# A change to a kernel

A Trainium2 kernel in raw Bass. Each change is traced through the code before it is run; then its result is given, and at the end why.

## The inputs

From the reference program:

~~~python
D_MODEL = 1024
BATCH = 1
SEQ = 256
DEPTH = 1
DEC_BATCH = 8
DEC_SEQ = 8
PAST_LEN = 2048
PAGE_SIZE = 128
LRU_WIDTH = D_MODEL
LRU_HEADS = 16
LRU_BLOCK = LRU_WIDTH // LRU_HEADS
LRU_C = 8.0
CONV_A_WIDTH = 4
SC_WIDTH = D_MODEL
CONV_B_WIDTH = 3
IN_WIDTH = 2 * LRU_WIDTH + 3 * SC_WIDTH + 2 * D_MODEL
N_EXPERTS = 32
TOP_K = 4
D_FF = D_MODEL
SWIGLU_LIMIT = 7.0
SWIGLU_ALPHA = 1.702
MOE_BLOCK = 128
LN_EPS = 1e-5
DEEPNORM_ALPHA = (2.0 * DEPTH) ** 0.25
DEEPNORM_BETA = (8.0 * DEPTH) ** -0.25
kernel_name = "hawk_shortconv_moe_deepnorm_step"
_drawn_inputs = setup_inputs
def setup_inputs(seed: int = 0) -> dict:
    key = jax.random.key(seed)
    ks = jax.random.split(key, 26)
    nrm = lambda k, shape, scale: scale * jax.random.normal(k, shape, jnp.float32)
    u = jax.random.uniform(ks[9], (DEPTH, LRU_WIDTH), jnp.float32, 0.9, 0.999)
    a0 = u ** (1.0 / LRU_C)
    lru_lambda = jnp.log(a0) - jnp.log1p(-a0)
    return {
        "x_prompt": nrm(ks[0], (BATCH, SEQ, D_MODEL), 1.0),
        "x_sample": nrm(ks[1], (DEC_BATCH, DEC_SEQ, D_MODEL), 1.0),
        "state_rglru_h": nrm(ks[2], (DEPTH, DEC_BATCH, LRU_WIDTH), 0.5),
        "state_rglru_conv": nrm(ks[3], (DEPTH, DEC_BATCH, CONV_A_WIDTH - 1, LRU_WIDTH), 1.0),
        "state_shortconv": nrm(ks[4], (DEPTH, DEC_BATCH, CONV_B_WIDTH - 1, SC_WIDTH), 1.0),
        "w_in": nrm(ks[5], (DEPTH, D_MODEL, IN_WIDTH), D_MODEL ** -0.5),
        "b_in": nrm(ks[6], (DEPTH, IN_WIDTH), 0.02),
        "conv_a_w": nrm(ks[7], (DEPTH, CONV_A_WIDTH, LRU_WIDTH), CONV_A_WIDTH ** -0.5),
        "conv_a_b": nrm(ks[8], (DEPTH, LRU_WIDTH), 0.02),
        "lru_wa": nrm(ks[10], (DEPTH, LRU_HEADS, LRU_BLOCK, LRU_BLOCK), LRU_BLOCK ** -0.5),
        "lru_ba": nrm(ks[11], (DEPTH, LRU_WIDTH), 0.02),
        "lru_wx": nrm(ks[12], (DEPTH, LRU_HEADS, LRU_BLOCK, LRU_BLOCK), LRU_BLOCK ** -0.5),
        "lru_bx": nrm(ks[13], (DEPTH, LRU_WIDTH), 0.02),
        "lru_lambda": lru_lambda,
        "conv_b_w": nrm(ks[14], (DEPTH, CONV_B_WIDTH, SC_WIDTH), CONV_B_WIDTH ** -0.5),
        "w_out": nrm(ks[15], (DEPTH, D_MODEL, D_MODEL), DEEPNORM_BETA * D_MODEL ** -0.5),
        "ln1_g": 1.0 + nrm(ks[16], (DEPTH, D_MODEL), 0.02),
        "ln1_b": nrm(ks[17], (DEPTH, D_MODEL), 0.02),
        "router_w": nrm(ks[18], (DEPTH, D_MODEL, N_EXPERTS), D_MODEL ** -0.5),
        "router_b": nrm(ks[19], (DEPTH, N_EXPERTS), 0.01),
        "w_gu": nrm(ks[20], (DEPTH, N_EXPERTS, D_MODEL, 2 * D_FF), D_MODEL ** -0.5),
        "b_gu": nrm(ks[21], (DEPTH, N_EXPERTS, 2 * D_FF), 0.02),
        "w_down": nrm(ks[22], (DEPTH, N_EXPERTS, D_FF, D_MODEL), DEEPNORM_BETA * D_FF ** -0.5),
        "b_down": nrm(ks[23], (DEPTH, N_EXPERTS, D_MODEL), 0.02),
        "ln2_g": 1.0 + nrm(ks[24], (DEPTH, D_MODEL), 0.02),
        "ln2_b": nrm(ks[25], (DEPTH, D_MODEL), 0.02),
    }
def setup_inputs(seed=0):
    import zlib
    import numpy as np
    out = dict(_drawn_inputs(seed))
    spreads = {}
    factors = {'lru_ba': 8.0,
     'lru_bx': 7.129,
     'router_b': 3.084,
     'b_gu': 8.0,
     'b_down': 6.379,
     'ln2_g': 2.85,
     'ln2_b': 2.807}
    for name, (base, spread) in spreads.items():
        noise = np.random.default_rng([zlib.crc32(name.encode()), seed]).standard_normal(out[name].shape)
        drawn = base * np.exp(spread * noise) if base else spread * noise
        out[name] = __import__('jax').numpy.asarray(drawn.astype(out[name].dtype))
    for name, factor in factors.items():
        out[name] = (out[name] * factor).astype(out[name].dtype)
    return out
~~~

## The kernel

This version passes the check below. Parts that the changes do not touch are left out, as marked.

~~~python
from contextlib import ExitStack
import concourse.bass as bass
from concourse import mybir
P = 128
D = 1024
KC = D // P
SEQ, DB, DS = 256, 8, 8
NS = DB * DS
T = SEQ + NS
TILES = [(0, P), (P, P), (2 * P, NS)]
IN_W = 7 * D
NP = 7 * KC
RING = 4
SLOTS, UNITS = 11, 6
HALVED = (0, 1, 2, 4, 10)
SLOT_OF = (2, 0, 1, 4, 3, 5, 6, 7, 8, 9, 10)
FREED, SPLIT = SLOTS, SLOTS + 4
WIDE = 4 * D
# ... lines 19 to 21 left out
NE, TOPK, FF = 32, 4, 1024
ROWS = 64
MAX_EXTRA = T * TOPK // ROWS
NB = (T + ROWS - 1) // ROWS
HALF = 512
ALPHA = 2.0 ** 0.25
EPS = 1e-5
LIMIT, SW_ALPHA = 7.0, 1.702
XA, GA, BG, CG, V, MA, MB = range(7)
ORDER = [XA, CG, V, GA, BG, MA, MB]
CAW, CAB, LBA, LBX, LAM, CBW, BIN = 0, 32, 40, 48, 56, 64, 88
# ... lines 33 to 43 left out
T_ORDER = (2, 0, 1)
XT_BANK = {2: 5, 0: 0, 1: 2}
LG_BANK = {2: 4, 0: 5, 1: 0}
EARLY = {4: 2, 5: 3, 6: 0, 7: 1}
# ... lines 48 to 51 left out
        self.eng, self.sem, self.n, self.off = eng, sem, 0, 0
# ... lines 53 to 56 left out
def hybrid_layer(nc, x_prompt, x_sample, state_h, state_conv, state_sc, w_in, b_in, conv_a_w,
# ... lines 58 to 62 left out
    with ctx:
        def sb(name, shape, dt=F32):
            return ctx.enter_context(nc.sbuf_tensor(name, shape, dt))
        def sem(name):
            return ctx.enter_context(nc.semaphore(name))
# ... lines 68 to 70 left out
        slot = 4 * WIDE
# ... lines 72 to 75 left out
        def place(name, shape, offset, dt=F32):
            return nc.alloc_sbuf_tensor_at(name, shape, dt, offset=base + offset)
# ... lines 78 to 89 left out
        bias_raw = place("bias_raw", [P, 3 * HALF], 2 * slot)[:, :]
        dat = [0]
        def in_dsm(n):
            dat[0] += n
            assert dat[0] <= 2 * D
# ... lines 95 to 104 left out
        x_tok = place("x_tok", [P, 3, D], XT)
        x1 = place("x1", [P, 3, D], X1)
        y_acc = x_tok
        wab = x1[:, 0:2, :].rearrange("p a (c n) -> p a c n", c=KC)
        st_rows = x1[:, 2, :]
        x_hi = place("x_hi", [P, KC, T], 6 * slot, F32R)
        x_lo = place("x_lo", [P, KC, T], 6 * slot + 10 * D, F32R)
        ln_b = place("ln_b", [P, D], 7 * slot)[:, :]
        ln_g = place("ln_g", [P, D], 7 * slot + 4 * D)[:, :]
        mixT = place("mixT", [P, KC, T], MID)
        xT = place("xT", [P, KC, T], MID)
        so_rows = x1[NS:NS + 54, 2, :]
        bias4 = small_tile("bias4", [P, 3, HALF], F32R)
        onehot = small_tile("onehot", [P, 3, ROWS])
        posT4 = small_tile("posT4", [P, T], F32R)
        ident = small_tile("ident", [P, P])
        onehotT = small_tile("onehotT", [P, 2, T], F32R)
        upper = place("upper", [P, P], at[0] - 8 * T)
        ones = place("ones", [P, P], at[0] - 8 * T + 4 * P)
        rb = place("rb", [P, 2 * NE], at[0] - 8 * T + 8 * P)
        upper_r = place("upper_r", [P, P], at[0] - 8 * T + 8 * P + 8 * NE, F32R)
        ones_r = place("ones_r", [P, P], at[0] - 8 * T + 12 * P + 8 * NE, F32R)
        iota = small_tile("iota", [P, ROWS])[:, :]
        rw = small_tile("rw", [P, KC, NE])
        esel4 = place("esel4", [P, 2, 2, ROWS], at[0] - 4 * KC * NE, F32R)
        posm = small_tile("posm", [P, 3, NE])
        stat = place("stat", [P, 3, 2, 6], at[0] - 4 * 3 * NE)
# ... lines 132 to 137 left out
        mv = small_tile("mv", [P, 3, 8])
# ... lines 139 to 141 left out
        PS = ctx.enter_context(nc.psum_tensor("PS", [P, 8, HALF], F32))
        tiles = place("tiles", [P, 12 * T + 2 * P], 5 * slot)
        bgt, cgt, vt, gel, tma, tmb, xc, tr, ti, rr, aa, sq = (tiles[:, i * T:(i + 1) * T] for i in range(12))
        wcur = tiles[:, 12 * T:12 * T + 2 * P].rearrange("p (a n) -> p a n", a=2)
# ... lines 146 to 149 left out
        def halves(ap):
            return ap.rearrange("p (a n) -> p a n", a=2)
        def pr(t):
            return t[:, 0:SEQ]
        def sm(t):
            return t[:, SEQ:T].rearrange("p (b s) -> p b s", b=DB)
        mid = place("mid", [P, MID_SIZE // 4], MID)
# ... lines 157 to 162 stand in the diff
        th = mid[:, 4 * HALF:5 * HALF]
        hT_f = th
        xgT = xgT_f.rearrange("p (j a r) -> p j a r", j=4, a=2)
        hT = hT_f.rearrange("p (j a r) -> p j a r", j=4, a=2)
        th_last = xg_sb
        hT_last = th_last.rearrange("p (j a r) -> p j a r", j=4, a=2)
        gm, up = PS[:, 0, :], PS[:, 1, :]
        pos4 = mid[:, 5 * HALF - 3 * P:5 * HALF].rearrange("p (t a h e) -> p t a h e", t=3, a=2, h=2)
        rat = [0]
        def route(n):
            rat[0] += n
            assert rat[0] <= D
# ... lines 175 to 178 left out
        mask = place("mask", [P, 3, NE], XT + 8 * D + 4 * (rat[0] - 96), F32R)
# ... lines 180 to 195 left out
        ln2_in = sem("ln2_in")
        last_in = [sem(f"last_in{h}") for h in range(4)]
        unit_in = [sem(f"unit_in{s}") for s in range(SLOTS)]
# ... lines 199 to 222 left out
        xg_half, tx_half, xgT_half = sem("xg_half"), sem("tx_half"), sem("xgT_half")
        xg_done, xg_ok, tx_done, xgT_ok = (sem(n) for n in ("xg_done", "xg_ok", "tx_done", "xgT_ok"))
        spread_done, ohT_ok = sem("spread_done"), sem("ohT_ok")
        used = sem("used")
        gm_ok, th_ok, h_ok, ht_done, hT_ok, yhi_ok, ylo_ok = (
            sem(n) for n in ("gm_ok", "th_ok", "h_ok", "ht_done", "hT_ok", "yhi_ok", "ylo_ok"))
# ... lines 229 to 240 stand in the diff
        out_hi = place("out_hi", [P, HALF_K, D], 10 * slot, F32R)
        out_lo = place("out_lo", [P, HALF_K, D], slot, F32R)
        out2_hi = place("out2_hi", [P, HALF_K, D], 9 * slot, F32R)
        out2_lo = place("out2_lo", [P, HALF_K, D], 8 * slot, F32R)
        def half_of(n, h):
            if n == 0:
# ... lines 247 to 249 left out
            return ring[:, 2 * SLOT_OF[n % SLOTS] + h, :]
        def rows_at(n):
            return [half_of(n, k // 2)[:, k % 2 * D:(k % 2 + 1) * D] for k in range(4)]
        mix_s = place("mix_s", [P, 2, 2, HALF_K, P], X1, F32R)
        mix2_hi = place("mix2_hi", [P, 2, HALF_K, P], 7 * slot + 8 * D, F32R)
        mix2_lo = place("mix2_lo", [P, KC, T], MID, F32R)
        def mix_of(t, ks=slice(0, HALF_K)):
            return mixT[:, ks, t * P:(t + 1) * P]
        ln2g, ln2b = half_of(UNITS * NE, 0)[:, 0:D], half_of(UNITS * NE, 0)[:, D:2 * D]
        squares = half_of(UNITS * NE, 1)[:, 0:D]
        total, mean, square, spread, root, inverse, newton = (mv[:, :, k] for k in range(7))
        def placed(n):
            e, u = n // UNITS, n % UNITS
            if e < NE - 2:
                return e, u
            n -= UNITS * (NE - 2)
            return (NE - 2 + n // 4, n % 4) if n < 8 else (NE - 2 + (n - 8) // 2, 4 + n % 2)
        def landed(n, it):
            twice = 2 if (n - UNITS * LOOP) % SLOTS < 2 * UNITS - SLOTS else 1
            return it * (16 * twice) + 16 * (n // SLOTS + 1 + (n % SLOTS in HALVED))
# ... lines 270 to 272 left out
        def _(sp):
            def load_piece(q):
                if q >= RING:
                    sp.wait_ge(lo_ok, q - RING + 1)
                col = ORDER[q % 7] * D + (q // 7) * P
# ... lines 278 to 285 left out
            def load_unit(n, e=None):
                k, src = rows_of_unit(n, e)
                h = 2 * SLOT_OF[n % SLOTS]
                sp.dma_start(ring[:, h:h + 2, :].rearrange("p h (j n) -> p (h j) n", j=k // 2), src)\
                  .then_inc(unit_in[n % SLOTS], 16)
# ... lines 291 to 298 left out
            rows = 0
            for src, n in ((conv_a_w, 32), (conv_a_b, 8), (lru_ba, 8), (lru_bx, 8), (lru_lambda, 8), (conv_b_w, 24)):
                v = src[0] if n > 8 else src
                sp.dma_start(vrows[rows:rows + n, 0, :], v.rearrange("a (c p) -> (a c) p", p=P)).then_inc(prm_in, 16)
                rows += n
# ... lines 304 to 314 left out
            def load_bias(a):
                for h in range(2):
                    rows = slice(64 * a + 32 * h, 64 * a + 32 * h + NE)
                    sp.dma_start(bias_raw[rows, 0:2 * HALF].rearrange("p (b n) -> p b n", b=2),
                                 b_gu[0].rearrange("e (b a n) -> a e b n", a=2, b=2)[a]).then_inc(bias_in, 16)
                    sp.dma_start(bias_raw[rows, 2 * HALF:3 * HALF],
                                 b_down[0, :, a * HALF:(a + 1) * HALF]).then_inc(bias_in, 16)
# ... lines 322 to 337 left out
            sp.dma_start(rb[:, 0:NE], router_b[0:1, :].to_broadcast([P, NE])).then_inc(misc_in, 16)
            sp.dma_start(ln_g, ln1_g[0:1, :].to_broadcast([P, D])).then_inc(ln_in, 16)
# ... lines 340 to 343 left out
            sp.dma_start(ln_b, ln1_b[0:1, :].to_broadcast([P, D])).then_inc(ln_in, 16)
# ... lines 345 to 364 left out
            for n in range(SLOTS, UNITS * (LOOP + 2)):
                sp.wait_ge(used, n - SLOTS + 1)
# ... lines 367 to 375 left out
            n_more = sp.value_load(pairs[0:1, 1:2], min_val=0, max_val=MAX_EXTRA // 2)
            with sp.If(n_loop > 1):
                with sp.Fori(1, n_loop) as it:
                    for s in range(2):
                        e = sp.value_load(items[0:1, 0, ds(2 * it + (s + 1), 1)], min_val=0, max_val=NE - 1)
                        for u in range(UNITS):
                            j = UNITS * s + u
                            before = (j - SLOTS if j >= SLOTS else
                                      j - 2 * UNITS if j >= 2 * UNITS - SLOTS else j + SLOTS - 2 * UNITS)
                            sp.wait_ge(used, it * (2 * UNITS) + (UNITS * LOOP + before + 1))
                            load_unit(UNITS * LOOP + j, e)
            for n in range(UNITS * (LOOP + 2), UNITS * NE - 2):
                sp.wait_ge(used, n_more * (2 * UNITS) + (n - SLOTS + 1))
                load_unit(n)
            for n in range(UNITS * NE - 2, UNITS * NE):
                sp.wait_ge(used, n_more * (2 * UNITS) + (n - SLOTS + 1))
                for h in range(2):
                    load_half(n, h).then_inc(last_in[n % 2 * 2 + h], 16)
# ... lines 394 to 405 stand in the diff
            pool.memset(upper[:, :], 1.0).then_inc(pool_own, 1)
            pool.memset(ones[:, :], 1.0).then_inc(const_ok, 1)
            pool.wait_ge(pool_own, 2)
            pool.affine_select(out=ident[:, :], in_=ident[:, :], compare_op=ALU.not_equal, fill=1.0,
                               base=0, pattern=[[-1, P]], channel_multiplier=1).then_inc(const_ok, 1)
            pool.affine_select(out=upper[:, :], in_=upper[:, :], compare_op=ALU.is_gt, fill=0.0,
                               base=0, pattern=[[1, P]], channel_multiplier=-1).then_inc(const_ok, 1)
# ... lines 413 to 419 left out
        def _(act):
            def split_high(q):
# ... lines 422 to 424 left out
                act.activation(w_hi[:, q % RING], raw[:, q % RING], ACT.Copy).then_inc(hi_ok, 1)
            act.dma_start(x_tok[0:NS, 2, :], x_sample.rearrange("b s d -> (b s) d")).then_inc(x_in[2], 16)
            for k in range(KC):
# ... lines 428 to 430 left out
                act.activation(x_hi[:, k, :], PS[:, k, 0:T], ACT.Copy).then_inc(proj_taken, 1)
# ... lines 432 to 434 left out
            act.activation(prm, PS[:, 6, 0:NPRM], ACT.Copy).then_inc(gates_taken, 1)
            act.wait_ge(st_turned, 1)
            act.activation(stT, PS[:, 7, 0:KC * 48].rearrange("p (k r) -> p k r", k=KC), ACT.Copy)\
# ... lines 438 to 440 left out
            act.activation(spt[:, 0, :], spt[:, 1, :], ACT.Exp, scale=-1.0).then_inc(prm_ok, 1)
            for q in range(NP):
                c, j = q // 7, q % 7
                m = ORDER[j]
                bias = prm[:, BIN + m * KC + c:BIN + m * KC + c + 1]
# ... lines 446 to 449 left out
                if q == 11:
                    act.wait_ge(bias_in, 128)
                    act.activation(bias4[:, :, :].rearrange("p b n -> p (b n)"), bias_raw, ACT.Copy)\
                       .then_inc(bias_hi, 1)
                if j == 3 and c in EARLY:
                    k = EARLY[c]
                    act.wait_ge(wout_in[k // 2], 16)
                    act.activation(out_hi[:, k, :], out_rows(k // 2)[:, k % 2, :], ACT.Copy).then_inc(outhi_ok, 1)
                if j == 4 and c == KC - 1:
                    act.wait_ge(wcur_ok, KC)
                    act.wait_ge(block_ok, HALF_K + 1)
                    for t in range(2):
                        act.activation(mix_s[:, t, 0], mix_of(t), ACT.Copy).then_inc(mixhi_ok, 1)
                act.wait_ge(proj_done, q + 1)
                ps = PS[:, j % 6, 0:T]
                if m == XA:
                    act.wait_ge(xa_free, c + 1)
                    act.activation(xa_p[:, 3:259], pr(ps), ACT.Identity, bias=bias)
                    act.activation(xa_s[:, :, 3:11], sm(ps), ACT.Identity, bias=bias).then_inc(proj_taken, 1)
                elif m in (CG, V, BG):
                    if m == CG and c > 0:
                        act.wait_ge(merged_ok, c)
                    act.activation({CG: cgt, V: vt, BG: bgt}[m], ps, ACT.Identity, bias=bias).then_inc(proj_taken, 1)
                elif m == GA:
                    act.activation(gel, ps, ACT.Gelu_apprx_tanh, bias=bias).then_inc(proj_taken, 1)
                else:
                    dst, o = (tma, c) if m == MA else (tmb, KC + c)
                    if m == MA:
                        act.wait_ge(block_ok, c + 1)
                    act.activation(dst, ps, ACT.Tanh, bias=bhalf[:, o:o + 1], scale=0.5).then_inc(proj_taken, 1)
                if j == 6:
# ... lines 481 to 486 left out
                    act.activation(tr, tr, ACT.Tanh, bias=sp2[:, c:c + 1], scale=sp2[:, c:c + 1]).then_inc(t_ok, 1)
                    act.wait_ge(t_ok, c + 1)
                    act.activation(sq, tr, ACT.Sqrt).then_inc(sq_ok, 1)
            def turned(q):
                t0, n = TILES[T_ORDER[q]]
# ... lines 492 to 497 left out
                act.activation(xT[:, :, t0:t0 + n], src, ACT.Copy).then_inc(x1T_ok, 1)
            for k in range(HALF_K):
                act.wait_ge(wout_in[2 + k // 2], 16)
                act.activation(out2_hi[:, k, :], out_rows(2 + k // 2)[:, k % 2, :], ACT.Copy).then_inc(out2hi_ok, 1)
            act.wait_ge(block_ok, KC + 1)
            for t in range(2):
                act.activation(mix2_hi[:, t], mix_of(t, slice(HALF_K, KC)), ACT.Copy).then_inc(mix2hi_ok, 1)
            act.wait_ge(wout_done, 1)
            act.activation(x1[0:NS, 2, HALF:D], PS[64:64 + NS, 4, :], ACT.Copy).then_inc(shifted, 1)
            for q, t in enumerate(T_ORDER):
                n = TILES[t][1]
                act.wait_ge(var_ok, q + 1)
                act.activation(mv[0:n, t, 3:4], mv[0:n, t, 2:3], ACT.Sqrt).then_inc(std_ok, 1)
# ... lines 511 to 513 left out
            t0, n = TILES[T_ORDER[2]]
            for h in range(2):
                act.wait_ge(x1_turned, 3 + h)
                act.activation(xT[:, 4 * h:4 * h + 4, t0:t0 + n],
                               PS[:, XT_BANK[T_ORDER[2]] + h, :].rearrange("p (k m) -> p k m", m=n), ACT.Copy)\
                   .then_inc(x1T_ok, 1)
            act.wait_ge(so_turned, 1)
            act.activation(so_rows.rearrange("r (a n) -> r a n", a=2), PS[0:54, 6:8, :], ACT.Copy)\
# ... lines 522 to 524 left out
            def take_xg(count):
                act.wait_ge(xg_done, count)
                act.activation(xg_sb, PS[:, XB, :], ACT.Copy).then_inc(xg_ok, 1)
            def take_xgT(count):
                act.wait_ge(tx_done, count)
                act.activation(xgT_f, PS[:, TB, :], ACT.Copy).then_inc(xgT_ok, 1)
            act.wait_ge(xg_done, 1)
            act.activation(xg_sb[:, 0:2 * P], PS[:, XB, 0:2 * P], ACT.Copy).then_inc(xg_half, 1)
            act.activation(xg_sb[:, 2 * P:], PS[:, XB, 2 * P:], ACT.Copy).then_inc(xg_ok, 1)
            act.wait_ge(tx_half, 1)
            act.activation(xgT_f[:, 0:2 * P], PS[:, TB, 0:2 * P], ACT.Copy).then_inc(xgT_half, 1)
            act.wait_ge(tx_done, 1)
            act.activation(xgT_f[:, 2 * P:], PS[:, 7, 2 * P:], ACT.Copy).then_inc(xgT_ok, 1)
            act.wait_ge(pos_turned, 1)
            act.activation(posT4[:, :], PS[:, 6, 0:T], ACT.Copy).then_inc(posT_ok, 1)
            act.wait_ge(so_ok, 1)
            row = 0
            for dst, n in ((h_prompt[0], 1), (h_sample[0], 8), (conv_prompt[0, 0], 3),
                           (conv_sample[0].rearrange("b j d -> (b j) d"), 24), (sc_prompt[0, 0], 2),
                           (sc_sample[0].rearrange("b j d -> (b j) d"), 16)):
                act.dma_start(dst, so_rows[row:row + n, :]).then_inc(so_out, 16)
                row += n
            def one_expert(i, it):
                act.wait_ge(gm_ok, 2 * it + (i + 1))
                act.activation(th, gm, ACT.Tanh, scale=SW_ALPHA / 2).then_inc(th_ok, 1)
# ... lines 550 to 552 left out
                act.activation(hT_f, PS[:, TB, :], ACT.Copy, scale=0.5).then_inc(hT_ok, 1)
                if i + 1 < NE:
                    take_xgT(2 * it + (rows_in(i) + 1))
                act.wait_ge(used, 2 * UNITS * it + UNITS * (i + 1))
                for a in range(2):
                    act.activation(y_rows(a, 0), PS[64 * a:64 * a + 64, XB, :], ACT.Copy).then_inc(yhi_ok, 1)
# ... lines 559 to 562 left out
            n_more = act.value_load(pairs[0:1, 1:2], min_val=0, max_val=MAX_EXTRA // 2)
# ... lines 564 to 566 left out
            take_xg(2 * n_more + rows_in(LOOP + 2))
            take_xgT(2 * n_more + rows_in(LOOP + 2))
            for i in range(LOOP + 2, NE - 2):
                one_expert(i, n_more)
            i, twice = NE - 1, 2 * n_more
            act.wait_ge(gm_ok, twice + i)
            act.activation(th, gm, ACT.Tanh, scale=SW_ALPHA / 2).then_inc(th_ok, 1)
            take_xg(twice + rows_in(i))
# ... lines 575 to 580 stand in the diff
            act.activation(th_last, PS[:, TB, :], ACT.Copy, scale=0.5).then_inc(hT_ok, 1)
            act.wait_ge(rg_ok, 2)
            for s, (missing, bank) in enumerate(((2, XB), (0, 1))):
                act.wait_ge(used, 2 * UNITS * n_more + (UNITS * NE - missing))
                for a in range(2):
                    rows = slice(64 * a, 64 * a + 64)
# ... lines 587 to 600 stand in the diff
            mm = pe.matmul
            def keep_warm(n, bank):
                for _ in range(n):
                    mm(PS[:, bank, :], ones_r[:, :], bias4[:, 0, :], start=True, stop=True)
            def keep_busy(n, bank):
                for _ in range(n):
                    mm(PS[:, bank, 0:P], ones[:, :], ones[:, :], start=True, stop=True)
# ... lines 608 to 610 left out
            def turn_tokens(t, k):
                t0, n = TILES[t]
                return pe.transpose(PS[:, k, t0:t0 + n], x_tok[0:n, t, k * P:(k + 1) * P], ident[0:n, 0:n])
# ... lines 614 to 621 left out
            def turn_rows():
                pe.wait_ge(prm_in, 112)
                pe.transpose(PS[:, 6, 0:BIN], vrows[0:BIN, 0, :], ident[0:BIN, 0:BIN])
                pe.transpose(PS[:, 6, BIN:NPRM], vrows[0:7 * KC, 1, :], ident[0:7 * KC, 0:7 * KC])\
                  .then_inc(prm_turned, 1)
                pe.wait_ge(st_in, 48)
                for k in range(KC):
                    last = pe.transpose(PS[:, 7, k * 48:(k + 1) * 48], st_rows[0:48, k * P:(k + 1) * P],
                                        ident[0:48, 0:48])
                last.then_inc(st_turned, 1)
            for q in range(NP):
# ... lines 633 to 636 left out
                for k in range(KC):
                    if q == 0:
                        pe.wait_ge(xlo_ok, k + 1)
                    for n, (w, x) in enumerate(((w_hi, x_hi), (w_hi, x_lo), (w_lo, x_hi))):
                        last = mm(PS[:, j % 6, 0:T], w[:, q % RING, k, :], x[:, k, :],
# ... lines 642 to 645 left out
                if j == 6:
# ... lines 647 to 649 left out
                    for a in range(2):
                        mm(PS[:, 6 + a, 0:T], wcur[:, a, :], xc, start=True, stop=True).then_inc(gates_done, 1)
            pe.wait_ge(proj_taken, KC + 7 * KC)
            def project(k):
                t0, n = TILES[2]
                for a in range(2):
                    last = mm(PS[64 * a:64 * a + n, 4, :], mixT[:, k, t0:t0 + n],
                              out_rows(k // 2)[:, k % 2, a * HALF:(a + 1) * HALF], start=(k == 0), stop=(k == KC - 1))
                return last
            def project_split(t, a, second, ks=range(HALF_K)):
                cols = slice(a * HALF, (a + 1) * HALF)
                for k in ks:
                    if second:
                        pe.wait_ge(out2lo_ok, k + 1)
                        x_hi2, x_lo2 = mix2_hi[:, t, k, :], mix2_lo[:, HALF_K + k, t * P:(t + 1) * P]
                        w_hi2, w_lo2 = out2_hi[:, k, cols], out2_lo[:, k, cols]
# ... lines 666 to 702 left out
            def logits(q):
                t = T_ORDER[q]
                t0, n = TILES[t]
# ... lines 706 to 734 left out
            mm(PS[:, 5, 2 * NE:3 * NE], ones_r[:, :], mask[:, 0, :], start=False, stop=True).then_inc(rank_done, 1)
# ... lines 736 to 766 left out
            def combine(t, par, bank):
                t0, n = TILES[t]
# ... lines 769 to 782 left out
            def unit(n, it):
                pe.wait_ge(unit_in[n % SLOTS], landed(n, it))
# ... lines 785 to 796 left out
            def one_expert(i, it):
# ... lines 798 to 810 left out
                for u in range(4):
# ... lines 812 to 822 left out
                    last.then_inc(used, 1)
# ... lines 824 to 834 left out
                if i > 0:
                    pe.wait_ge(c_taken, 6 * it + 3 * i)
# ... lines 837 to 852 left out
                if i > 0:
                    pe.wait_ge(c_taken, 6 * it + (3 * i + 1))
# ... lines 855 to 857 left out
                for u in range(2):
# ... lines 859 to 866 left out
                    last.then_inc(used, 1)
# ... lines 868 to 871 left out
            n_more = pe.value_load(pairs[0:1, 1:2], min_val=0, max_val=MAX_EXTRA // 2)
# ... lines 873 to 875 left out
            pe.wait_ge(ylo_ok, 2 * n_more + (LOOP + 2))
            gather(2 * n_more + rows_in(LOOP + 2))
            pe.wait_ge(xg_ok, 2 * n_more + rows_in(LOOP + 2))
            turn_x(xg_sb, tx_done)
            for i in range(LOOP + 2, NE - 2):
                one_expert(i, n_more)
            def gate_up(n):
                for u in range(4):
                    w = unit(n + u, n_more)
                    for j in range(2):
                        for b in range(2):
                            for a in range(2):
                                last = mm(PS[64 * a:64 * a + 64, b, :], xgT[:, 2 * (u % 2) + j, u // 2, :],
                                          w[2 * j + b][:, a * HALF:(a + 1) * HALF],
                                          start=False, stop=(u == 3 and j == 1))
                    last.then_inc(used, 1)
            def spread(s):
                mm(PS[:, TB, 0:T], chosen(s), posT4[:, :], start=True, stop=True).then_inc(spread_done, 1)
            def down(w, h, u, rows, bank):
                for j in rows:
                    for a in range(2):
                        last = mm(PS[64 * a:64 * a + 64, bank, :], h[:, j, u, :],
                                  w[j][:, a * HALF:(a + 1) * HALF], start=False, stop=(u == 1 and j == 3))
                return last
            i, n, twice = NE - 1, UNITS * (NE - 2), 2 * n_more
            pe.wait_ge(xgT_ok, twice + rows_in(i - 1))
            gate_up(n)
            spread(0)
# ... lines 904 to 907 left out
            pe.wait_ge(c_taken, 6 * n_more + 3 * (i - 1))
# ... lines 909 to 919 left out
            pe.wait_ge(c_taken, 6 * n_more + (3 * (i - 1) + 1))
# ... lines 921 to 923 left out
            spread(1)
            add_down_bias(0, XB)
            down(unit(n + 8, n_more), hT, 0, range(4), XB).then_inc(used, 1)
# ... lines 927 to 929 left out
            down(unit(n + 9, n_more), hT, 1, range(4), XB).then_inc(used, 1)
            add_down_bias(1, 1)
            pe.wait_ge(hT_ok, twice + (i + 1))
            for u in range(2):
                w = rows_at(n + 10 + u)
                for half in range(2):
                    pe.wait_ge(last_in[2 * u + half], 16)
                    last = down(w, hT_last, u, (2 * half, 2 * half + 1), 1)
                last.then_inc(used, 1)
# ... lines 939 to 955 stand in the diff
            dve.memset(xa_p[:, 0:3], 0.0).then_inc(xa_free, 1)
            link(dve.memset(cv_p[:, 0:2], 0.0))
            def split_low(q):
                dve.wait_ge(hi_ok, q + 1)
                dve.tensor_tensor(w_lo[:, q % RING], raw[:, q % RING], w_hi[:, q % RING].bitcast(F32),
                                  ALU.subtract).then_inc(lo_ok, 1)
            dve.wait_ge(const_ok, 3)
            dve.tensor_copy(upper_r[:, :], upper[:, :])
            dve.tensor_copy(ones_r[:, :], ones[:, :]).then_inc(consts_r, 1)
            for k in range(KC):
# ... lines 966 to 968 left out
                dve.tensor_tensor(x_lo[:, k, :], PS[:, k, 0:T], x_hi[:, k, :].bitcast(F32), ALU.subtract)\
# ... lines 970 to 996 left out
            def stt(out, in0, scalar, in1, op0, op1):
                return dve.scalar_tensor_tensor(out=out, in0=in0, scalar=scalar, in1=in1, op0=op0, op1=op1)
            def bias_low(c, a):
                if c == 1:
                    dve.wait_ge(bias_hi, 1)
                rows = slice(64 * a + 32, 64 * a + 64)
                part = bias4[rows, c - 1, :]
                return dve.tensor_tensor(part, bias_raw[rows, (c - 1) * HALF:c * HALF], part.bitcast(F32), ALU.subtract)
            def out_low(c, h):
                k, cols = EARLY[c], slice(h * HALF, (h + 1) * HALF)
                dve.wait_ge(outhi_ok, c - 3)
                dve.tensor_tensor(out_lo[:, k, cols], out_rows(k // 2)[:, k % 2, cols],
                                  out_hi[:, k, cols].bitcast(F32), ALU.subtract).then_inc(outlo_ok, 1)
            def constants():
                dve.memset(items[0:1, :, :], 0.0).then_inc(zero_ok, 1)
                id4 = ident[:, :].rearrange("p (a h e) -> p a h e", a=2, h=2)
                dve.tensor_tensor(where4[:, :, :], id4[:, :, 0, :], id4[:, :, 1, :], ALU.add)
                link(dve.tensor_scalar(shift, iota[:, 0:NB + 1], -1.0, float(ROWS), ALU.add, ALU.mult))
                for a in range(2):
                    rows = slice(a * ROWS, (a + 1) * ROWS)
                    dve.tensor_scalar(row_at[rows, :], shift[rows, :], row_no[rows, 0:1], float(1 - a * ROWS),
# ... lines 1018 to 1113 left out
            def normalise(t, n, src, count, g, b):
# ... lines 1115 to 1128 left out
                if count == 2:
                    stt(x1[0:n, t, 0:HALF], x1[0:n, t, 0:HALF], r, b[0:n, 0:HALF], ALU.mult, ALU.add).then_inc(x1_ok, 1)
# ... lines 1131 to 1147 left out
            for q, t in enumerate(T_ORDER):
# ... lines 1149 to 1152 left out
                for h in range(2):
                    dve.wait_ge(wout_done, {2: 1, 0: 2 + h, 1: 4 + h}[t])
                    cols = slice(h * HALF, (h + 1) * HALF)
# ... lines 1156 to 1162 left out
                normalise(t, n, halves(x1[0:n, t, :]), q, ln_g, ln_b).then_inc(x1_ok, 1)
# ... lines 1164 to 1206 left out
            dve.tensor_tensor(gate[:, :, :], ek, es.unsqueeze(2).to_broadcast([P, 3, NE]), ALU.mult).then_inc(gate_ok, 1)
# ... lines 1208 to 1247 left out
            def take_row_gates(s):
                dve.wait_ge(rg_done, s + 1)
                dve.tensor_copy(row_gate[:, s, :], PS[:, TB, T:T + 2]).then_inc(rg_ok, 1)
            def scaled_low(s, count, bank, to):
                for a in range(2):
                    rows = slice(64 * a, 64 * a + 64)
# ... lines 1254 to 1258 left out
            def one_expert(i, it, before, row, following):
# ... lines 1260 to 1265 left out
                dve.wait_ge(used, 2 * UNITS * it + (UNITS * i + 4))
                dve.tensor_scalar(gm, gm, LIMIT, None, ALU.min).then_inc(gm_ok, 1)
                link(dve.tensor_scalar(up, up, LIMIT, -LIMIT, ALU.min, ALU.max))
                if i > 0:
                    dve.wait_ge(spread_done, 2 * it + (i + 1))
                    dve.tensor_scalar(onehotT[:, s, :], PS[:, TB, 0:T], row, None, ALU.is_equal).then_inc(ohT_ok, 1)
                dve.wait_ge(th_ok, 2 * it + (i + 1))
                link(stt(th, th, 1.0, gm, ALU.add, ALU.mult))
                stt(th, up, 1.0, th, ALU.add, ALU.mult).then_inc(h_ok, 1)
                if i == NE - 3:
                    take_row_gates(0)
                if i == 0:
                    dve.wait_ge(spread_done, 1)
                    dve.tensor_scalar(onehotT[:, s, :], PS[:, CB[1], 0:T], row, None, ALU.is_equal).then_inc(ohT_ok, 1)
                    dve.wait_ge(gate_ok, 1)
                    dve.wait_ge(items_ok, 1)
                    dve.wait_ge(used, 5)
                for q, t in enumerate((2, 1, 0)):
                    count = 6 * it + (3 * i + q + 1)
                    last = begin(t) if i == 0 else add(t, before, count, CB[t])
                    last.then_inc(c_taken, 1)
# ... lines 1287 to 1289 left out
            n_more = dve.value_load(pairs[0:1, 1:2], min_val=0, max_val=MAX_EXTRA // 2)
# ... lines 1291 to 1299 left out
            link.off = n_more * 4
            low_part(2 * n_more + (LOOP + 2))
            dve.wait_ge(xg_done, 2 * n_more + (LOOP + 3))
            pick(0, LOOP + 2)
            e_last = listed(2 * n_more + 2)
            for i in range(LOOP + 2, NE - 2):
                one_expert(i, n_more, e_last if i == LOOP + 2 else i - 1, row_at[:, 0:1], (i + 1,))
            def activate(s, units, count, h):
                dve.wait_ge(used, 2 * UNITS * n_more + units)
# ... lines 1309 to 1311 left out
                dve.tensor_scalar(onehotT[:, s, :], PS[:, TB, 0:T], row_at[:, 0:1], None, ALU.is_equal)\
                   .then_inc(ohT_ok, 1)
                dve.wait_ge(th_ok, count)
                link(stt(h, h, 1.0, gm, ALU.add, ALU.mult))
                stt(h, up, 1.0, h, ALU.add, ALU.mult).then_inc(h_ok, 1)
            i, twice = NE - 1, 2 * n_more
            low_part(twice + (i - 1))
            dve.wait_ge(xg_done, twice + rows_in(i - 1))
            pick(1, i)
            activate(0, UNITS * (i - 1) + 4, twice + i, th)
            take_row_gates(1)
# ... lines 1323 to 1345 stand in the diff
            link(dve.tensor_tensor(newton, inverse, inverse, ALU.mult))
            link(dve.tensor_tensor(newton, newton, spread, ALU.mult))
# ... lines 1348 to 1356 stand in the diff
_OUTS = [(1, SEQ, D), (DB, DS, D), (1, 1, D), (1, 1, 3, D), (1, 1, 2, D), (1, DB, D), (1, DB, 3, D), (1, DB, 2, D)]
def kernel(**inputs):
    import numpy as _np
    import concourse.bacc as _bacc
    from concourse import mybir as _mybir
    from concourse.bass_utils import run_bass_kernel_spmd as _run
    nc = _bacc.Bacc("TRN2", target_bir_lowering=False, num_devices=1, dynamic_dma_scratch_size=64)
# ... lines 1364 to 1373 left out
~~~

## The check

Each version is built for the chip and then run in the instruction-level simulator with its race detector on. The run must end, and the outputs must be finite and agree with the reference within bounds. A version can fail by a data race, a semaphore race, a deadlock, NaN or inf, wrong values, a read of memory that it has not written, or a refusal by the build. The simulator fills memory that was never written with NaN and refuses most reads of bytes that still belong to an earlier tile.

## Change 1, to the kernel above

~~~diff
--- before.py
+++ after.py
@@ -157,6 +157,13 @@
         xg_sb, xgT_f = (mid[:, i * HALF:(i + 1) * HALF] for i in range(2))
         ys = place("ys", [P, 2, HALF], MID + 8 * HALF, F32R)
         ys_last = place("ys_last", [P, 2, HALF], (2 * SLOT_OF[UNITS * NE % SLOTS] + 1) * 2 * WIDE + 4 * D, F32R)
+        free_slot = SLOT_OF[(UNITS * NE + 1) % SLOTS] * slot
+        onehot_f = place("onehot_f", [P, 2, 3 * NS], free_slot, F32R)
+        fold = place("fold", [P, P], free_slot + 4 * 6 * NS)
+        y_f = place("y_f", [P, HALF], free_slot + 2 * D)[:, :]
+        x_f = place("x_f", [P, HALF], free_slot + 4 * D)[:, :]
+        ln2g_f = place("ln2g_f", [P, HALF], free_slot + 6 * D)[:, :]
+        ln2b_f = place("ln2b_f", [P, HALF], free_slot + 8 * D)[:, :]
         def y_rows(a, low, to=ys):
             first = ROWS * (a ^ low)
             return to[first:first + ROWS, a, :]
@@ -229,12 +236,15 @@
         c_done, c_taken = sem("c_done"), sem("c_taken")
         rg_done, rg_ok = sem("rg_done"), sem("rg_ok")
         out_ok, out_sem, so_out = sem("out_ok"), sem("out_sem"), sem("so_out")
+        y_f_in, onehot_f_ok, folded = sem("y_f_in"), sem("onehot_f_ok"), sem("folded")
         sum_ok, mean_ok, square_ok, spread2_ok, root_ok = (
             sem(n) for n in ("sum_ok", "mean_ok", "square_ok", "spread2_ok", "root_ok"))
         dve_own, dve_end = sem("dve_own"), sem("dve_end")
         block = ctx.enter_context(nc.Block())
         win_v = w_in[0].rearrange("(k p) n -> p k n", p=P)
         wout_v = w_out[0].rearrange("(k p) n -> p k n", p=P)
+        def sample_half(a):
+            return y_sample.rearrange("b s d -> (b s) d")[:, a * HALF:(a + 1) * HALF]
         def out_rows(j):
             return ring[:, (4, 7, 16, 17)[j], :].rearrange("p (k n) -> p k n", k=2)
         HALF_K = KC // 2
@@ -394,12 +404,19 @@
             sp.wait_ge(used, n_more * (2 * UNITS) + (UNITS * NE - SLOTS + 1))
             sp.dma_start(ln2g, ln2_g[0:1, :].to_broadcast([P, D])).then_inc(ln2_in, 16)
             sp.dma_start(ln2b, ln2_b[0:1, :].to_broadcast([P, D])).then_inc(ln2_in, 16)
+            sp.wait_ge(used, n_more * (2 * UNITS) + (UNITS * NE - SLOTS + 2))
+            for a in range(2):
+                rows, cols = slice(64 * a, 64 * a + 64), slice(a * HALF, (a + 1) * HALF)
+                sp.dma_start(ln2g_f[rows, :], ln2_g[0:1, cols].to_broadcast([64, HALF])).then_inc(ln2_in, 16)
+                sp.dma_start(ln2b_f[rows, :], ln2_b[0:1, cols].to_broadcast([64, HALF])).then_inc(ln2_in, 16)
             for q, (t, _) in enumerate(LAST_SUMS):
                 t0, n = TILES[t]
                 sp.wait_ge(out_ok, q + 1)
-                dst = y_prompt[0, t0:t0 + n, :] if t < 2 else y_sample.rearrange("b s d -> (b s) d")
-                sp.dma_start(dst, x1[0:n, t, :]).then_inc(out_sem, 16)
-            sp.wait_ge(out_sem, 48)
+                if t < 2:
+                    sp.dma_start(y_prompt[0, t0:t0 + n, :], x1[0:n, t, :]).then_inc(out_sem, 16)
+                else:
+                    sp.dma_start(sample_half(0), x_f[0:64, :]).then_inc(out_sem, 16)
+            sp.wait_ge(out_sem, 64)
         @block.gpsimd
         def _(pool):
             pool.memset(ident[:, :], 0.0).then_inc(pool_own, 1)
@@ -575,6 +592,9 @@
             act.wait_ge(ht_done, twice + i)
             act.activation(hT_f, PS[:, TB, :], ACT.Copy, scale=0.5).then_inc(hT_ok, 1)
             take_xgT(twice + rows_in(i))
+            act.wait_ge(c_taken, 6 * n_more + (3 * (i - 1) + 1))
+            for a in range(2):
+                act.dma_start(y_f[64 * a:64 * a + 64, :], y_acc[0:NS, 2, a * HALF:(a + 1) * HALF]).then_inc(y_f_in, 16)
             act.wait_ge(gm_ok, twice + (i + 1))
             act.activation(th_last, gm, ACT.Tanh, scale=SW_ALPHA / 2).then_inc(th_ok, 1)
             act.wait_ge(ht_done, twice + (i + 1))
@@ -587,14 +607,20 @@
                     act.activation(y_rows(a, 0, (ys, ys_last)[s]), PS[rows, bank, :], ACT.Copy, scale=row_gate[rows, s, s:s + 1])\
                        .then_inc(yhi_ok, 1)
             for q, (t, _) in enumerate(LAST_SUMS):
-                n = TILES[t][1]
-                act.wait_ge(sum_ok, q + 1)
-                act.activation(mean[0:n, t:t + 1], total[0:n, t:t + 1], ACT.Copy, scale=-1.0 / D).then_inc(mean_ok, 1)
+                if t < 2:
+                    act.wait_ge(sum_ok, q + 1)
+                    sums, y = total[:, t:t + 1], y_acc[:, t, :]
+                else:
+                    act.wait_ge(folded, 1)
+                    sums, y = PS[:, 3, 0:1], y_f
+                act.activation(mean[:, t:t + 1], sums, ACT.Copy, scale=-1.0 / D).then_inc(mean_ok, 1)
                 act.wait_ge(mean_ok, q + 1)
-                act.activation(squares[0:n, :], y_acc[0:n, t, :], ACT.Square, bias=mean[0:n, t:t + 1],
-                               accum_out=square[0:n, t:t + 1]).then_inc(square_ok, 1)
+                act.activation(squares[:, 0:D if t < 2 else HALF], y, ACT.Square, bias=mean[:, t:t + 1],
+                               accum_out=square[:, t:t + 1]).then_inc(square_ok, 1)
             act.wait_ge(spread2_ok, 1)
             act.activation(root, spread, ACT.Sqrt).then_inc(root_ok, 1)
+            act.wait_ge(out_ok, 3)
+            act.dma_start(sample_half(1), x_f[64:128, :]).then_inc(out_sem, 16)
             act.wait_ge(so_out, 96)
         @block.tensor
         def _(pe):
@@ -939,17 +965,26 @@
             def last_sums(s, a):
                 for t, bank in LAST_SUMS:
                     t0, n = TILES[t]
-                    last = mm(PS[0:n, bank + a, :], onehotT[:, s, t0:t0 + n], (ys, ys_last)[s][:, a, :],
-                              start=(s == 0), stop=(s == 1))
+                    y = (ys, ys_last)[s][:, a, :]
+                    if t < 2:
+                        last = mm(PS[:, bank + a, :], onehotT[:, s, t0:t0 + n], y, start=(s == 0), stop=(s == 1))
+                    else:
+                        last = mm(PS[:, bank, :], onehot_f[:, s, NS * (1 - a):NS * (3 - a)], y,
+                                  start=(s == 0 and a == 0), stop=(s == 1 and a == 1))
                     if s == 1 and a == 1:
                         last.then_inc(c_done, 1)
             pe.wait_ge(ylo_ok, twice + i)
             pe.wait_ge(c_taken, 6 * n_more + 3 * i)
+            pe.wait_ge(onehot_f_ok, 1)
             last_sums(0, 0)
             last_sums(0, 1)
             for a in range(2):
                 pe.wait_ge(ylo_ok, 2 * n_more + (NE + a))
                 last_sums(1, a)
+            pe.wait_ge(sum_ok, 3)
+            mm(PS[:, 3, 0:2], fold[:, :], mv[:, 2, 0:2], start=True, stop=True).then_inc(folded, 1)
+            pe.wait_ge(square_ok, 3)
+            mm(PS[:, 3, 8:10], fold[:, :], mv[:, 2, 2:4], start=True, stop=True).then_inc(folded, 1)
         @block.vector
         def _(dve):
             link = Chain(dve, dve_own)
@@ -1323,23 +1358,34 @@
             for q, t in enumerate((2, 1, 0)):
                 add(t, i - 2, 6 * n_more + (3 * (i - 1) + q + 1), CB[t]).then_inc(c_taken, 1)
             activate(1, UNITS * (i - 1) + 8, twice + (i + 1), th_last)
+            dve.memset(onehot_f[:, :, 0:NS].bitcast(F32), 0.0)
+            dve.memset(onehot_f[:, :, 2 * NS:3 * NS].bitcast(F32), 0.0)
+            for h in range(2):
+                dve.tensor_tensor(fold[:, 64 * h:64 * h + 64], ident[:, 0:64], ident[:, 64:128], ALU.add)
+            dve.tensor_copy(onehot_f[:, :, NS:2 * NS], onehotT[:, :, 2 * P:T].bitcast(F32)).then_inc(onehot_f_ok, 1)
             scaled_low(0, twice + i, XB, ys)
             scaled_low(1, twice + NE, 1, ys_last)
             dve.memset(mv[NS:P, 2, :], 1.0)
             for q, (t, bank) in enumerate(LAST_SUMS):
-                n = TILES[t][1]
                 dve.wait_ge(c_done, 6 * n_more + (3 * (NE - 2) + q + 1))
-                y = halves(y_acc[0:n, t, :])
-                dve.scalar_tensor_tensor(out=y, in0=PS[0:n, bank:bank + 2, :], scalar=1.0, in1=y,
-                                         op0=ALU.mult, op1=ALU.add, accum_out=total[0:n, t:t + 1]).then_inc(sum_ok, 1)
-            dve.wait_ge(ln2_in, 32)
+                if t < 2:
+                    y, added = halves(y_acc[:, t, :]), PS[:, bank:bank + 2, :]
+                else:
+                    dve.wait_ge(y_f_in, 32)
+                    y, added = y_f, PS[:, bank, :]
+                dve.scalar_tensor_tensor(out=y, in0=added, scalar=1.0, in1=y,
+                                         op0=ALU.mult, op1=ALU.add, accum_out=total[:, t:t + 1]).then_inc(sum_ok, 1)
+            dve.wait_ge(ln2_in, 96)
             for q, (t, _) in enumerate(LAST_SUMS):
-                n = TILES[t][1]
                 if q == 2:
-                    dve.wait_ge(square_ok, 3)
-                    dve.tensor_scalar(spread, square, 1.0 / D, EPS, ALU.mult, ALU.add).then_inc(spread2_ok, 1)
+                    dve.wait_ge(square_ok, 2)
+                    dve.tensor_scalar(spread[:, 0:2], square[:, 0:2], 1.0 / D, EPS, ALU.mult, ALU.add)
+                    dve.wait_ge(folded, 2)
+                    dve.tensor_scalar(spread[:, 2:3], PS[:, 3, 8:9], 1.0 / D, EPS, ALU.mult, ALU.add)\
+                       .then_inc(spread2_ok, 1)
                 dve.wait_ge(mean_ok, q + 1)
-                last = stt(x1[0:n, t, :], y_acc[0:n, t, :], mean[0:n, t:t + 1], ln2g[0:n, :], ALU.add, ALU.mult)
+                x, y, g = (x1[:, t, :], y_acc[:, t, :], ln2g) if t < 2 else (x_f, y_f, ln2g_f)
+                last = stt(x, y, mean[:, t:t + 1], g, ALU.add, ALU.mult)
             link = Chain(dve, dve_end)
             dve.wait_ge(root_ok, 1)
             link(dve.reciprocal(inverse, root))
@@ -1348,9 +1394,8 @@
             link(dve.tensor_scalar(newton, newton, -0.5, 1.5, ALU.mult, ALU.add))
             link(dve.tensor_tensor(inverse, inverse, newton, ALU.mult))
             for q, (t, _) in enumerate(LAST_SUMS):
-                n = TILES[t][1]
-                stt(x1[0:n, t, :], x1[0:n, t, :], inverse[0:n, t:t + 1], ln2b[0:n, :], ALU.mult, ALU.add)\
-                    .then_inc(out_ok, 1)
+                x, b = (x1[:, t, :], ln2b) if t < 2 else (x_f, ln2b_f)
+                stt(x, x, inverse[:, t:t + 1], b, ALU.mult, ALU.add).then_inc(out_ok, 1)
 _INS = ["x_prompt", "x_sample", "state_rglru_h", "state_rglru_conv", "state_shortconv", "w_in", "b_in", "conv_a_w",
         "conv_a_b", "lru_wa", "lru_ba", "lru_wx", "lru_bx", "lru_lambda", "conv_b_w", "w_out", "ln1_g", "ln1_b",
         "router_w", "router_b", "w_gu", "b_gu", "w_down", "b_down", "ln2_g", "ln2_b"]
~~~

### Trace

1. Hunks in order.
- Placement: `onehot_f`, `fold`, `y_f`, `x_f`, `ln2g_f`, `ln2b_f` at `free_slot`.
- Semaphores `y_f_in`, `onehot_f_ok`, `folded`; helper `sample_half`.
- SP: four more `ln2_in` DMAs, the sample output in one half, `out_sem` 64.
- ACT: two DMAs filling `y_f` after a `c_taken` wait; the tile 2 mean from `PS[:, 3, 0:1]`; squares over 128 rows; the second sample output DMA.
- PE: tile 2 sums packed into one bank through `onehot_f`, then two `fold` matmuls into bank 3.
- DVE: builds `onehot_f` and `fold`; packed tile 2 sums, spread in two parts, final scaling on `x_f`.

2. Placement. `UNITS * NE` is 192 and 193 % 11 = 6, so `SLOT_OF[6]` = 6. The ln2 rows and `squares` use 192 % 11 = 5, slot 5. Inside slot 6: `onehot_f` is 2·192·4 = 1536 bytes, which equals `4 * 6 * NS`; `fold` is 512 more, to 2048 = 2D. The four [P, 512] tiles take 2048 bytes each, ending at 10240 of 16384. Nothing overlaps.

3. Is slot 6 free? The last unit in it is 182. `range(UNITS * NE - 2, ...)` loads 190 and 191 into indices 3 and 4, slots 4 and 3; units 183 to 189 have indices 7 to 10 and 0 to 2. SP waits `used` for 192 - 11 + 2 = 183, which unit 182's own increment supplies. ACT's `y_f` DMAs wait `c_taken` 6·n_more + 91. DVE gives that after `activate(0, UNITS * (i - 1) + 4, ...)`, which waits for `used` 184. The DVE writes follow `activate(1, ...)`, which waits for 188. All three writers come after the read.

4. `y_f` contents. At i = 31 the last adds run over t = 2, 1, 0 with counts 91, 92, 93. Count 91 is therefore tile 2, its last addition before the final sums. Later `y_acc` tile 2 is neither written nor used, as both users take `y_f`. The DMA puts columns 0:512 in rows 0:64 and 512:1024 in rows 64:128. DVE waits `y_f_in` 32, the full total of both transfers.

5. Could ACT's new wait close a cycle? DVE reaches count 91 after `take_row_gates(1)`, and needs the PE combine that follows `c_taken` 90. ACT's `hT_f` copy and `take_xgT(twice + rows_in(i))` are issued before the new wait. What ACT delays is `th_last`, which needs `gm_ok` i + 1, and DVE gives that in `activate(1)` after all three adds. PE also waits for 91 itself. PE lines 909 to 919 are left out, but no ACT product after the new wait can exist before those adds. No cycle is visible.

6. `onehot_f`. Columns 0:64 and 128:192 are zeros; 64:128 is the one-hot. For a = 0 the slice is 64:192, one-hot then zeros, so output rows 0:64 get half 0. For a = 1 it is 0:128, so rows 64:128 get half 1. The sequence in the bank is start at (0,0), then (0,1), (1,0), (1,1) without start. The first covers all 128 output partitions, so later products add properly, including the zeros. Stop and `c_done` come at (1,1).

7. Does DVE read `onehotT` too early? The Trainium skill's VectorE page warns that the pipeline drain alone does not make a same-engine read safe. The `is_equal` write is followed in `activate` by `link(stt(...))`, another stt, two memsets and two adds before the copy. The kernel's chain helper body is left out; even without it, several DVE instructions intervene, and the page gives one as enough on silicon. The linked wait also follows the write in the in-order queue.

8. Operand types. `onehot_f` is F32R; its memsets go through `.bitcast(F32)` and store zero, exactly representable either way. Could the build insist that an F32R matmul operand be produced as F32R? `tensor_copy(ones_r, ones)` hints at such care, but no line printed shows a refusal of a zero memset. The risk stays open and cannot be decided here. `fold` and `mv` are both F32. The DVE stt takes one PSUM input and one SBUF input; both SBUF inputs of the `fold` adds start at partition 0.

9. `fold`. `ident[:, 0:64] + ident[:, 64:128]` gives one where p mod 64 equals the column, copied to both halves. The product gives v[m] + v[m ± 64] on each row, the full 1024-column sum. PE waited `onehot_f_ok`, whose copy comes after `fold` on DVE.

10. Stale `mv` columns. The first fold reads columns 0 and 1 of tile 2. Rows 64:128 were set by `dve.memset(mv[NS:P, 2, :], 1.0)`; `total` is rewritten by `accum_out` on all rows. Rows 0:64 of column 1 come from LN1 statistics in partly hidden lines; product column 1 is unused. The second fold reads `square`, written by ACT, and `spread`, holding the LN1 root or 1.0. Both are finite and only the first product is taken. The memset and the later `total` write are both DVE, in queue order, with the two prompt sums between them if tile 2 is last.

11. Bank 3. The first fold waits `sum_ok` 3, so DVE has finished reading every final sum, wherever the left-out `LAST_SUMS` puts them. ACT reads column 0 after `folded` 1. PE writes 8:10 only after `square_ok` 3, issued after that read ended. DVE reads column 8 after `folded` 2. Access alternates strictly. Writes of `mean[:, 2]` follow fold one, and `spread[:, 2:3]` follows fold two.

12. Order of tiles. DVE takes `square[:, 0:2]` after `square_ok` 2. That is right if tile 2 is last in `LAST_SUMS`; that line is left out, and the `q == 2` arrangement assumes it. For the wait graph: DVE finishes all sums before waiting on ACT's `square_ok` and `mean_ok`; fold one, mean, square, fold two, spread and root then follow in a line. The unincremented `spread[:, 0:2]` write precedes the incremented one on the same in-order engine, as `upper_r` before `ones_r` already does.

13. Mean and scale. The mean is -sum/1024 on both halves; squares of 512 columns per row fold to the full sum, divided by D plus EPS. `ln2_in` totals 6·16 = 96. `x_f` is written, then scaled after `root_ok` and the linked steps. `x_f` rows 0:64 and 64:128 go out through SP and ACT, after `out_ok`. `out_sem` receives 2 + 1 + 1 transfers, 64, the only value awaited, so no subset can satisfy it.

14. Weighing. No printed line gives a fault. The riskiest new access is the reuse of slot 6 by two DMA queues and DVE, closed by `UNITS * NE - SLOTS + 2` and the `c_taken` 91 wait. Residual doubts are the bitcast zero memset feeding an F32R operand and the unseen order of `LAST_SUMS`. The forecast is a pass.

Verdict before the run: it passes the check (chance of passing: 83 in 100).

### Result

The version failed with a data race.

~~~text
RaceCondition: Single-core race (core 0)
WRITE(mv_84) without proper synchronization with prior op WRITE(mv_84) which is DVE instruction #979, but this WRITE is only synchronized with DVE instructions through #978.
Prior Instruction I-9170 : DVE Memset out=[dt.float32@mv_84_set+1552:[[24, 64], [1, 8]]] mode=Const constant=1065353216 
Current Instruction I-9183 : DVE TensorScalarPtr wait:S[y_f_in]>=32 out=[dt.float32@y_f_93_set:[[512, 128], [1, 512]], dt.float32@mv_84_set+16:[[24, 128], [8, 1]]] in=[dt.float32@PS_set+1024:[[4096, 128], [1, 512]], 1, dt.float32@y_f_93_set:[[512, 128], [1, 512]]] op0=AluOpType.mult reverse0=False op1=AluOpType.add reverse1=False apply_transpose=False is_tensor_scalar_addr=False is_scalar_tensor_tensor=True is_tensor_tensor_scan=False negate_second_output=False  update:S[sum_ok]++1
~~~

## Trying a fix

The prior write, I-9170, is `dve.memset(mv[NS:P, 2, :], 1.0)`: 64 * 24 + 16 = 1552, eight columns on rows 64:128. The current write, I-9183, is the final-sums stt for tile 2; its accumulator output starts at 2 * 8 = 16, the `total` column, on 128 rows. Before the change that output stopped at `0:n`, 64 rows, and missed the memset. Now `accum_out=total[:, t:t + 1]` reaches it. The memset, DVE #979, carries no increment, and the waits on `c_done` and `y_f_in` cover DVE only through #978. A repair can make DVE wait for the memset's completion before that stt. Dropping the memset would leave `mean` and `spread` rows unfilled for the two `fold` reads, so linking it is the repair. Later writes of tile 2 follow `folded`, hence `sum_ok`.

~~~diff
--- before.py
+++ after.py
@@ -1366,5 +1366,5 @@
             scaled_low(0, twice + i, XB, ys)
             scaled_low(1, twice + NE, 1, ys_last)
-            dve.memset(mv[NS:P, 2, :], 1.0)
+            link(dve.memset(mv[NS:P, 2, :], 1.0))
             for q, (t, bank) in enumerate(LAST_SUMS):
                 dve.wait_ge(c_done, 6 * n_more + (3 * (NE - 2) + q + 1))
~~~

The link gives the memset an increment of `dve_own` and likely a wait for it, as around the other dependent DVE steps, so every final sum follows its completion. The count is one higher, after `link.off` is set and outside any loop, and the later chain uses `dve_end`. No new cycle arises, since the wait is on DVE's own earlier work. What remains is a second fault hidden so far, in bank 3, `LAST_SUMS` or the numbers; a pass is likely. Chance of passing: 85 in 100.

The patched version passed the check.

The run confirms that the memset, once linked, no longer races with the sum, and it showed no second fault; the patched version was not run on a chip. The patch cures the fault with one wait of DVE on its own memset and keeps the whole change. The `Chain` body is left out, as is whatever last wrote the `mean` and `spread` rows that the cause calls unfilled without the memset. Linking is not the only repair that the printed code allows. The memset could likely also stand above the `tensor_copy` that increments `onehot_f_ok`, since PE waits for that before the final sums and DVE waits for `c_done`; this was not run.

## Why change 1 failed

Program order on DVE does not count for the checker, as its message shows: a later DVE write to the same bytes needs a wait or an explicit drain that covers the earlier one. The last increment before the memset is likely the `ylo_ok` of `scaled_low(1, ...)`, whose body is left out; it lets PE finish, and DVE waits for `c_done`. In the old kernel only disjoint rows kept this memset and this sum apart.

On a chip harm is unlikely. The Trainium skill's VectorE page has the next operation start after the pipe empties, unless it is not held, and measures stale same-engine reads, gone after one intervening operation. The prompt sums likely intervene. The measurements described there are of a read after a write, not of two writes.

The trace in hindsight. Step 10 went wrong: "The memset and the later `total` write are both DVE, in queue order, with the two prompt sums between them". It had both facts, the memset rows and `total` rewritten on all rows, and took queue order as enough for the checker. Step 14's "No printed line gives a fault" is false for the same reason, and its "riskiest new access", the reuse of slot 6, was not where the race lay.

The printed code showed the gap. The kernel wraps dependent DVE operations in `link(...)`, even `newton` after `inverse`, while this memset had neither `link` nor `then_inc`.

Step 7 leaned partly on intervening operations too; that settles the chip's stale read, not the checker's demand. Its copy is unchanged in the patched version, so the check found no fault in it. The bitcast zero memset that step 8 left open also remains there, and the build took it. The slot and semaphore counts of steps 2, 3 and 13 hold.

To carry over. An unmarked memset behind the last increment that the widened instruction waits for, directly or through another engine, and with no explicit drain between the two, is covered by nothing in this checker.
